# Normalised input projections, four token mixers, and a Winograd-form output projection

A Trainium2 kernel in Tile, and a series of changes to it. Each change is traced through the code, then its result is given.

The kernel normalises 1024 tokens of width 2048, transposes them into high and low float32r halves `xh` and `xl`, and multiplies them with weights split the same way. A first pass, `small`, fills `so` with 264 narrow columns per token block: the B keys and values, the index keys, the `C_KR` columns and eight index-head weights. Most wider projections go to DRAM tiles, four mixers are driven as generator threads, and their gated results go to `y_d`. The output projection runs per 512 columns in `out_unit`, which forms seven block products in PSUM and adds them to the residual tiles `res`. Tensor instructions, and inside `guard` also Activation instructions, keep code order through `manual_schedule`; slots per tag and tracked reads and writes of each tile order other instructions.

## The kernel

This version passes the check below. Parts that the changes do not touch are left out, as marked.

~~~python
import math
from contextlib import ExitStack
import numpy as np
import concourse.bass as bass
import concourse.tile as tile
from concourse import mybir
F32 = mybir.dt.float32
F32R = mybir.dt.float32r
BF16 = mybir.dt.bfloat16
I32 = mybir.dt.int32
AF = mybir.ActivationFunctionType
ALU = mybir.AluOpType
AX = mybir.AxisListType
PSUM = bass.MemoryType.PSUM
P = 128
SEQ = 1024
DM = 2048
KT = DM // P
NB = SEQ // P
EPS = 1e-6
NEG = -1e30
LOW = -3e38
TOPK = 256.0
A_U, A_V, A_Z = 0, 512, 1024
B_Q, B_K, B_IQ, B_IK, B_Z = 1536, 2048, 2176, 2688, 2760
C_Q, C_KR, C_Z = 3272, 3784, 3848
D_Q, D_K, D_V, D_Z = 4360, 4872, 5384, 5896
GA, GB, GC, GD = 0, 512, 1024, 1536
SW = 264
def shape_constants():
# ... lines 31 to 45 left out
    return {"c_t5": t5, "c_band": band, "c_rope": rope, "c_ident": np.eye(P, dtype=f)}
def row_bc(ap, n, off=0):
    return bass.AP(ap.tensor, ap.offset + off, [[0, P], [1, n]])
class Driver:
    def __init__(self):
        self.t = 0.0
        self.threads = []
        self.busy = False
    def spawn(self, gen):
        th = [0.0, gen, None]
        self.threads.append(th)
        return th
    def ready(self, th):
        if th[2] is not None:
            if not th[2]():
                return False
            th[2] = None
        return th[0] <= self.t
    def step(self, th):
        try:
            r = next(th[1])
        except StopIteration:
            return False
        if callable(r):
            th[2] = r
        else:
            th[0] = self.t + (r or 0.0)
        return True
# ... lines 74 to 87 left out
    def until(self, cond):
        while not cond():
            self.pump()
            if not cond():
                self.t += 0.2
# ... lines 93 to 110 left out
def build(tc, i, out, dbg=None):
    nc = tc.nc
    V, A, T, G, S = nc.vector, nc.scalar, nc.tensor, nc.gpsimd, nc.sync
    ctx = ExitStack()
    pool = lambda name, **kw: tc.tile_pool(name=name, bufs=kw.pop("bufs", 1), **kw)
# ... lines 116 to 120 left out
    def dram(name, shape):
        dr[name] = tc.dram_tile(shape, F32, name=name)
        return dr[name]
# ... lines 124 to 148 left out
    def bank():
        return pa.tile([P, 512], F32, tag="sc", name="sc", bufs=3)
    freed = [0.0, 0.0, 0.0]
    def abank(lat):
        while freed[0] > drv.t:
            yield freed[0] - drv.t
        freed.append(drv.t + lat)
        del freed[0]
        return bank()
    def obank():
        return pa.tile([P, 512], F32, tag="po", name="po", bufs=1)
    ident = cp.tile([P, P], F32, name="ident")
    S.dma_start(ident, i["c_ident"])
    iw = cp.tile([P, NB, 8], F32, name="iw")
    def tok(ap, c0, n, m=None):
        v = ap.rearrange("(b p) c -> p b c", p=P)[:, :, c0:c0 + n]
        return v if m is None else v[:, 2 * m:2 * m + 2, :]
    def mm(o, l, r, start, stop):
        n = r.free_size()
        drv.t += n * 1.67e-3 if r.dtype == F32 else max(0.107, n * (0.42e-3 if n >= 256 else 1.67e-3))
        T.matmul(o, l, r, start=start, stop=stop, skip_group_check=True)
    def tr(o, t):
        drv.t += 0.109
        T.transpose(o, t, ident)
    def rsqrt(dst, a, t, V=nc.vector):
        V.tensor_scalar(dst.bitcast(I32), a.bitcast(I32), -0.5, float(0x5F3759DF), op0=ALU.mult, op1=ALU.add)
        for _ in range(3):
            V.tensor_tensor(t, dst, dst, op=ALU.mult)
            if V is G:
                V.tensor_tensor(t, t, a, op=ALU.mult)
                V.tensor_scalar(t, t, -0.5, 1.5, op0=ALU.mult, op1=ALU.add)
                V.tensor_tensor(dst, dst, t, op=ALU.mult)
            else:
                V.scalar_tensor_tensor(t, t, -0.5, a, op0=ALU.mult, op1=ALU.mult)
                V.scalar_tensor_tensor(dst, t, 1.5, dst, op0=ALU.add, op1=ALU.mult)
    def rms_scale(sums, m, d, eps=EPS, eng=None):
        V = eng or nc.vector
        a = sp.tile([P, m], F32, tag="rsa", name="rsa", bufs=2)
        t = sp.tile([P, m], F32, tag="rst", name="rst", bufs=2)
        r = sp.tile([P, m], F32, tag="rsr", name="rsr", bufs=2)
        V.tensor_scalar(a, sums, 1.0 / d, eps, op0=ALU.mult, op1=ALU.add)
        rsqrt(r, a, t, V)
        return r
    def norm_heads(dst, src, sq, m, d, gain):
        ss = sp.tile([P, m], F32, tag="nss", name="nss", bufs=2)
        A.activation(sq, src, AF.Square)
        V.tensor_reduce(ss, sq, axis=AX.X, op=ALU.add)
        r = rms_scale(ss, m, d)
        V.tensor_tensor(dst, src, r.unsqueeze(2).to_broadcast([P, m, d]), op=ALU.mult)
        V.tensor_tensor(dst, dst, gain[:, None, :].to_broadcast([P, m, d]), op=ALU.mult)
    def split(hi, lo, src):
        A.copy(hi, src)
        V.tensor_tensor(lo, src, hi.bitcast(F32), op=ALU.subtract)
    def stack(st, ps):
        split(st[0:64], st[64:128], ps[0:64])
    def stack2(a, b, ps):
        stack(a, ps)
        split(b[64:128], b[0:64], ps[64:128])
    def split_half(hi, lo, ps, a=0):
        r = slice(64 * a, 64 * a + 64)
        split(hi[r], lo[r], ps[r])
    def double(*ts, a=0):
        for t in ts:
            S.dma_start(t[64 - 64 * a:128 - 64 * a].bitcast(F32), t[64 * a:64 * a + 64].bitcast(F32))
    def bias_tables(t):
        jobs = ((i["d_rel_bias"], "c_band", bd_d, 257, 0, 0), (i["t5_bias"], "c_t5", t5_d, 32, 1176, 1568))
        for src, cname, dst, rows, at, o in jobs:
            for n, k0 in enumerate(range(0, rows, P)):
                kn = min(P, rows - k0)
                S.dma_start(t[:kn, at + 392 * n:at + 392 * n + 8], src[k0:k0 + kn])
                S.dma_start(t[:kn, at + 392 * n + 8:at + 392 * n + 392], i[cname][k0:k0 + kn])
        yield
        for src, cname, dst, rows, at, o in jobs:
            ps = bank()
            for n, k0 in enumerate(range(0, rows, P)):
                kn, c = min(P, rows - k0), at + 392 * n
                mm(ps[:8, :384], t[:kn, c:c + 8], t[:kn, c + 8:c + 392], n == 0, k0 + P >= rows)
            A.copy(t[0:8, o:o + 384], ps[:8, :384])
            S.dma_start(dst, t[0:8, o:o + 384])
        yield
    def big(tag, name):
        return tp.tile([P, 4, 512], F32R, tag=tag, name=name, bufs=8)
    xh = [[big("th", "xh") for _ in range(2)] for _ in range(4)]
    xl = [[big("tl", "xl") for _ in range(2)] for _ in range(4)]
    def xtok(t, kk, b):
        return t[kk // 4][b // 4][:, kk % 4, (b % 4) * P:(b % 4 + 1) * P]
    sopool = pool("so", side="right")
    so = sopool.__enter__().tile([P, NB, SW], F32, name="so")
    with pool("pr") as pr:
        swh = pr.tile([P, KT, SW], F32R, name="swh")
        swl = pr.tile([P, KT, SW], F32R, name="swl")
        gb = pr.tile([P, KT, P], F32, name="gb")
        iwr = pr.tile([P, KT, 8], F32, name="iwr")
        def load_sw(k):
            tag, n, ty = (("wr", 2, F32), ("wh", 3, F32R), ("wl", 3, F32R))[k // 2 % 3]
            raw = wp.tile([P, 2, 256], ty, tag=tag, name="sw", bufs=n).bitcast(F32)
            rows = w_in[k * P:(k + 2) * P]
            for c0, n, o in ((B_K, 128, 0), (B_IK, 64, 128), (C_KR, 64, 192)):
                S.dma_start(raw[:, :, o:o + n], rows[:, c0:c0 + n].rearrange("(k p) c -> p k c", p=P))
            return raw
        def split_sw(k, raw):
            hi = swh[:, k:k + 2, 0:256]
            A.copy(hi, raw)
            (V if k in (10, 14) else G).tensor_tensor(swl[:, k:k + 2, 0:256], raw, hi.bitcast(F32), op=ALU.subtract)
        banks = {}
        def small(b, k0=0, k1=KT):
            if k0 == 0:
                banks[b] = pp.tile([P, 512], F32, tag="pp", name="pp", bufs=4)
            po = banks[b]
            for k in range(k0, k1):
                lh, ll = xtok(xh, k, b), xtok(xl, k, b)
                mm(po[:, :SW], lh, swh[:, k], k == 0, False)
                mm(po[:, :SW], lh, swl[:, k], False, False)
                mm(po[:, :SW], ll, swh[:, k], False, k == KT - 1)
            if k1 == KT:
                A.copy(so[:, b], po[:, :SW])
        def load(b):
            xt = pr.tile([P, KT, P], F32, tag="xt", name="xt", bufs=3)
            for q in range(4):
                S.dma_start(xt[:, 4 * q:4 * q + 4],
                            x_d[b * P:(b + 1) * P, q * 512:(q + 1) * 512].rearrange("p (k c) -> p k c", k=4))
            return [xt[:, 4 * q:4 * q + 4] for q in range(4)]
        def sums(x4):
            ss = sp.tile([P, 4], F32, tag="xss", name="xss", bufs=2)
            s1 = sp.tile([P, 1], F32, tag="xs1", name="xs1", bufs=2)
            for q in range(4):
                junk = so[:, NB - 1, 0:256].bitcast(BF16).rearrange("p (k c) -> p k c", k=4)
                A.activation(junk, x4[q], AF.Square, accum_out=ss[:, q:q + 1])
            return x4, ss, s1
        def scale(x4, ss, s1, eng=G):
            V.tensor_reduce(s1, ss, axis=AX.X, op=ALU.add)
            with hi_prio():
                r = rms_scale(s1, 1, DM, eng=eng)
            for q in range(4):
                V.scalar_tensor_tensor(x4[q], x4[q], r[:, 0:1], gb[:, 4 * q:4 * q + 4], op0=ALU.mult, op1=ALU.mult)
            return x4
        def flip(b, x4):
            for q in range(4):
                ps = bank() if q else obank()
                for j in range(4):
                    tr(ps[:, j * P:(j + 1) * P], x4[q][:, j])
                bs = slice((b % 4) * P, (b % 4 + 1) * P)
                split(xh[q][b // 4][:, :, bs], xl[q][b // 4][:, :, bs], ps.rearrange("p (j c) -> p j c", j=4))
        xs = [load(0)]
        S.dma_start(gb, row_bc(i["norm_g"], DM).rearrange("p (k c) -> p k c", k=KT))
        xs.append(load(1))
        S.dma_start(iwr, w_in[:, B_IK + 64:B_IK + 72].rearrange("(k p) c -> p k c", p=P))
        raws = [load_sw(k) for k in range(0, 8, 2)]
        xs.append(load(2))
        raws += [load_sw(k) for k in range(8, KT, 2)]
        guard = tc.manual_schedule(engines={mybir.EngineType.PE, mybir.EngineType.Activation})
        guard.__enter__()
        n0 = sums(xs[0])
        scale(*n0, V)
        n1 = sums(xs[1])
        split(swh[:, :, 256:264], swl[:, :, 256:264], iwr)
        jobs = {0: [], 1: [(0, 0, 8), (1, 0, 8)], 2: [(0, 8, KT), (1, 8, KT)]}
        for b in range(NB):
            flip(b, xs[b])
            if b + 3 < NB:
                xs.append(load(b + 3))
            if b == 0:
                scale(*n1, V)
                for k in range(0, 8, 2):
                    split_sw(k, raws[k // 2])
            if b == 1:
                for k in range(8, KT, 2):
                    split_sw(k, raws[k // 2])
            if b + 2 < NB:
                scale(*sums(xs[b + 2]))
            for j in jobs.get(b, [(b - 1, 0, KT)]):
                small(*j)
        guard.__exit__(None, None, None)
        job = bias_tables(pr.tile([P, KT, P], F32, tag="xt", name="xt", bufs=3).rearrange("p k c -> p (k c)"))
# ... lines 323 to 328 left out
    def edge_mask(pl, n, rows, c0):
        m = pl.tile([P, n], F32, name="em")
        G.memset(m, 0.0)
        G.memset(m[rows, c0:c0 + 64], NEG)
        return m
    def gain_tile(pl, src, d, name, scale=None, off=0):
        t = pl.tile([P, d], F32, name=name)
        S.dma_start(t, row_bc(src, d, off))
        if scale is not None:
            V.tensor_scalar(t, t, scale, None, op0=ALU.mult)
        return t
# ... lines 340 to 342 left out
    def load_w(k, c0):
        early = c0 == B_IQ and k < 4
        with (ExitStack() if early else hi_prio()):
            raw = wp.tile([P, 2, 256], F32, tag="wr", name="wr", bufs=2)
            S.dma_start(raw, w_in[k * P:(k + 2) * P, c0:c0 + 256].rearrange("(k p) c -> p k c", p=P))
            hi = wp.tile([P, 2, 256], F32R, tag="wh", name="wh", bufs=3)
            lo = wp.tile([P, 2, 256], F32R, tag="wl", name="wl", bufs=3)
            A.copy(hi, raw)
            G.tensor_tensor(lo, raw, hi.bitcast(F32), op=ALU.subtract)
        return hi, lo
    def banks4():
        return [pp.tile([P, 512], F32, tag="pp", name="pp", bufs=4) for _ in range(4)]
    def project(c0, evac):
        pss = banks4()
        for k in range(0, KT, 2):
            wh, wl = load_w(k, c0)
            turns = [(kq, b) for kq in range(2) for b in range(NB)]
# ... lines 360 to 372 left out
    def project_t(c0, evac, before=None):
        pss = banks4()
        for k in range(0, KT, 2):
            wh, wl = load_w(k, c0)
            turns = [(kq, j, hf) for kq in range(2) for j in range(2) for hf in range(2)]
            if k in (0, KT - 2):
                turns.sort(key=lambda v: (v[1], v[2], v[0]))
            for kq, j, hf in turns:
                kk = k + kq
                o = pss[2 * j + hf]
                cs = slice(j * P, (j + 1) * P)
                h, l = xh[kk // 4][hf][:, kk % 4], xl[kk // 4][hf][:, kk % 4]
                mm(o, wh[:, kq, cs], h, kk == 0, False)
                mm(o, wh[:, kq, cs], l, False, False)
                mm(o, wl[:, kq, cs], h, False, kk == KT - 1)
                drv.pump()
        if before is not None:
            before()
        for j in range(2):
            for hf in range(2):
                evac(j, hf, pss[2 * j + hf])
    def htile():
        return hp.tile([P, 512], F32, tag="hs", name="hs", bufs=5)
    def ttile():
        return hp.tile([P, 512], F32, tag="ht", name="ht", bufs=1)
    pair = lambda t: t.rearrange("p (b c) -> p b c", b=2)
    def stage(m, ps):
        h = pair(htile())
        with hi_prio():
            A.copy(h, ps)
        return h
    def project_gate(c0, g0):
        for c in range(2):
            def evac(j, hf, ps):
                h = htile()
                with hi_prio():
                    A.activation(h, ps, AF.Tanh, scale=0.5)
                    V.scalar_tensor_tensor(h, h, 1.0, ps, op0=ALU.add, op1=ALU.mult)
                r0 = g0 + 256 * c + P * j
                S.dma_start(sz_d[r0:r0 + P, 512 * hf:512 * hf + 512], h)
            project_t(c0 + 256 * c, evac)
    def project_heads(c0, dst, gain):
        for c in range(2):
            def evac(m, ps):
                h = stage(m, ps)
                if gain is not None:
                    q = pair(ttile())
                    f = lambda t: t.rearrange("p b (h d) -> p (b h) d", d=64)
                    norm_heads(f(h), f(h), f(q), 8, 64, gain)
                S.dma_start(tok(dst, 256 * c, 256, m), h)
            project(c0 + 256 * c, evac)
    def duo(pl, src, c0, n, bufs=1):
        t = pl.tile([P, NB, P], F32, tag="duo", name="duo", bufs=bufs)[:, :, 0:n]
        S.dma_start(t, tok(src, c0, n))
        return t
    def turn(t, f, lat=2.6):
        for hf in range(2):
            ps = yield from abank(lat)
            for j in range(4):
                v = t[:, 4 * hf + j]
                tr(ps[:v.shape[-1], j * P:(j + 1) * P], v)
            f(slice(512 * hf, 512 * hf + 512), ps)
    def softmax(sS, s_lo, pieces, score, add):
        mx = sp.tile([P, 4], F32, tag="mx", name="mx", bufs=6)
        nm = sp.tile([P, 2], F32, tag="nm", name="nm", bufs=6)
# ... lines 438 to 444 left out
        den = sp.tile([P, 2], F32, tag="den", name="den", bufs=6)
# ... lines 446 to 448 left out
    def cut(w):
        return [w] if w <= 512 else [(w // 2 + 127) // P * P, w - (w // 2 + 127) // P * P]
    def runs(s0, end, near):
        out_ = []
        if end - near > s0:
            for w in cut(end - near - s0):
                out_.append((s0, w))
                s0 += w
        if near:
            out_.append((end - near, near))
        return out_
    def skew(pl, src, h):
        g = pl.tile([P, 256], F32, tag="gs", name="gs", bufs=2)
        S.dma_start(g, bass.AP(src.tensor, src.offset + h * P * 384 + 127, [[383, P], [1, 256]]))
        G.memset(g[0:64, 192:256], NEG)
        return g
    def vsplit(pl, v, bufs):
        vs = pl.tile([P, NB, P], F32R, tag="vs", name="vs", bufs=bufs)
        split(vs[:, :, 0:64], vs[:, :, 64:128], v)
        return vs
    def flow(pl, idx, groups, vs, state, fresh):
        yield lambda: state["turned"] == idx
        n, pend = 0, []
        while n < len(groups) or pend:
            if n < len(groups) and state["pend"] < 2:
# ... lines 474 to 477 left out
                ph = pl.tile([P, 512], F32R, tag="ph", name="ph", bufs=2)
                plo = pl.tile([P, 512], F32R, tag="pl", name="pl", bufs=2)
                full = []
                for a, (s, ins, c0) in enumerate(part):
                    for slot, src in enumerate(ins):
                        c = 256 * a + P * slot
                        if src is None:
                            for t in (ph, plo):
                                G.memset(t[:, c:c + P].bitcast(F32), 0.0)
                        else:
                            tr(ps[:, c:c + P], src)
                            full.append(c)
                cs = slice(full[0], full[-1] + P)
                split(ph[:, cs], plo[:, cs], ps[:, cs])
                state["pend"] += 1
                last = max(drv.t + 2.2, pend[-1][0] + 0.9 if pend else 0.0)
                pend.append((last, part, ph, plo))
                n += 2
                if n >= len(groups):
# ... lines 497 to 501 left out
            yield lambda: state["n"] == idx
            at, part, ph, plo = pend.pop(0)
            if fresh:
                at = max(at, state["free"])
            if at > drv.t:
                yield at - drv.t
            if fresh:
                state["po"], state["first"], fresh = obank(), True, False
            for a, (s, ins, c0) in enumerate(part):
                o = state["po"][:, c0:c0 + 256]
                mm(o, vs[:, s], ph[:, 256 * a:256 * a + 256], state["first"], False)
# ... lines 513 to 515 left out
    def gate(pl, row, c0, n):
        z = pl.tile([P, n], F32, tag="z", name="z", bufs=1)
        S.dma_start(z, sz_d[row:row + P, c0:c0 + n])
        return z
    SOFF = {b: sum(P * (c + 1) for c in range(2, b)) for b in range(2, NB + 1)}
    ipool, ikpool, iqpool = pool("ip"), pool("ikk"), pool("iq")
    ip = ipool.__enter__()
    score = ip.tile([P, SOFF[NB]], F32, name="score")
    ik = ikpool.__enter__()
    ikh = ik.tile([P, SEQ], F32R, name="ikh")
    ikl = ik.tile([P, SEQ], F32R, name="ikl")
    with pool("ik") as kp:
        V.tensor_scalar(iw, so[:, :, 256:264], float(8 ** -0.5) * 0.125, None, op0=ALU.mult)
        for _ in turn(so[:, :, 128:192], lambda s, ps: split_half(ikh[:, s], ikl[:, s], ps)):
            pass
        double(ikh, ikl)
        bk_gain = gain_tile(kp, i["b_k_gain"], 64, "bk_gain")
        kn = kp.tile([P, NB, 64], F32, name="kn")
        kq = kp.tile([P, NB, 64], F32, name="kq")
        norm_heads(kn, so[:, :, 0:64], kq, NB, 64, bk_gain)
        S.dma_start(tok(kn_d, 0, 64), kn)
        S.dma_start(tok(bv_d, 0, 64), so[:, :, 64:128])
        S.dma_start(tok(kr_d, 0, 64), so[:, :, 192:256])
    sopool.__exit__(None, None, None)
    for src, dst in ((t5_d, t5_r), (bd_d, bd_r)):
        S.dma_start(dst, bass.AP(src.tensor, src.offset, [[384, 8], [0, P], [1, 384]]))
    iqp = iqpool.__enter__()
    iq_tiles = {}
    def project_iq():
        for c in range(2):
            def evac(j, hf, ps):
                if j == hf == 0:
                    drv.until(lambda: c == 0 or "idx0" in done)
                    for hh in range(4):
                        iq_tiles[4 * c + hh] = iqp.tile([P, SEQ], F32R, tag="iqs", name="iqs", bufs=4)
                s = slice(512 * hf, 512 * hf + 512)
                a, b_ = iq_tiles[4 * c + 2 * j], iq_tiles[4 * c + 2 * j + 1]
                with hi_prio():
                    split(a[0:64, s], a[64:128, s], ps[0:64])
                    split(b_[64:128, s], b_[0:64, s], ps[64:128])
            project_t(B_IQ + 256 * c, evac)
            done.add(("iq", c))
    def index_thread():
        for c in range(2):
            yield lambda: ("iq", c) in done
            yield 3.0
            for b in range(2, NB):
                for hh in range(4):
                    hd = 4 * c + hh
                    s0 = 0
                    for w in cut(P * (b + 1)):
                        ps = yield from abank(1.6)
                        q = iq_tiles[hd][:, b * P:(b + 1) * P]
                        mm(ps[:, :w], q, ikh[:, s0:s0 + w], True, False)
                        mm(ps[:, :w], q, ikl[:, s0:s0 + w], False, True)
                        rl = iqp.tile([P, 512], F32, tag="rl", name="rl", bufs=3)
                        A.activation(rl[:, :w], ps[:, :w], AF.Relu)
                        sc = score[:, SOFF[b] + s0:SOFF[b] + s0 + w]
                        if hd == 0:
                            V.tensor_scalar(sc, rl[:, :w], iw[:, b, hd:hd + 1], None, op0=ALU.mult)
                        else:
                            V.scalar_tensor_tensor(sc, rl[:, :w], iw[:, b, hd:hd + 1], sc, op0=ALU.mult, op1=ALU.add)
                        s0 += w
            done.add("idx%d" % c)
    def topk(ip, maskb):
# ... lines 581 to 583 left out
        cnt = ip.tile([P, nq], F32, name="cnt")
        mi = ip.tile([P, nq], I32, name="mi")
        R = ip.tile([P, nq], I32, name="R")
        cand = ip.tile([P, nq], I32, name="cand")
        need = ip.tile([P, nq], F32, name="need")
        t1 = ip.tile([P, SEQ], BF16, name="t1")
        e1 = ip.tile([P, SEQ], BF16, name="e1")
        cum = ip.tile([P, SEQ], F32, name="cum")
        tq = ip.tile([P, SEQ], BF16, name="tq")
        def count(b, th, op, other=False):
            n = P * (b + 1)
            if other:
                t = tq[:, :n]
                G.tensor_scalar(t, score[:, SOFF[b]:SOFF[b] + n], th, None, op0=op)
                A.activation(t, t, AF.Copy, accum_out=cnt[:, b - 2:b - 1])
                return
            V.tensor_scalar(t1[:, :n], score[:, SOFF[b]:SOFF[b] + n], th, None, op0=op, op1=ALU.add,
                            accum_out=cnt[:, b - 2:b - 1])
# ... lines 602 to 627 left out
    def b_attention(ap, maskb):
        kkh = ap.tile([P, SEQ], F32R, name="kkh")
        kkl = ap.tile([P, SEQ], F32R, name="kkl")
# ... lines 631 to 636 left out
        def unit(idx, hp_, b):
            yield lambda: hp_ in heads and state["scored"] == idx and state["turned"] >= idx - 1
            gs, qs = heads[hp_]
            W = P * (b + 1)
            near = min(W, 256)
            sS = []
            for a in range(2):
                sS.append(ap.tile([P, SEQ], F32, tag="sS", name="sS", bufs=4))
                if b >= 2:
                    gm = ap.tile([P, 256], F32, tag="gm", name="gm", bufs=2)
# ... lines 647 to 649 left out
                def score_(ps, s0, w):
                    q = qs[a][:, b * P:(b + 1) * P]
                    mm(ps, q, kkh[:, s0:s0 + w], True, False)
                    mm(ps, q, kkl[:, s0:s0 + w], False, True)
                def add_(s0, w):
                    return gm[:, 256 - w:] if s0 + w == W else maskb[:, SOFF[b] + s0:SOFF[b] + s0 + w]
# ... lines 656 to 660 left out
            if b % 2:
# ... lines 662 to 664 left out
                t = ap.tile([P, 512], F32, tag="yt", name="yt", bufs=1)[0:64]
                y = ap.tile([P, 256], F32, tag="y", name="y", bufs=1)
# ... lines 667 to 677 left out
        def setup(hp_):
            nat = duo(ap, qb_d, P * hp_, P)
            gs = [skew(ap, t5_r, 2 * hp_ + a) for a in range(2)]
            yield 3.5 if hp_ else 10.0
            yield lambda: state["scored"] >= 8 * hp_
            qs = [ap.tile([P, SEQ], F32R, tag="qs", name="qs", bufs=2) for _ in range(2)]
            yield from turn(nat, lambda s, ps: stack2(qs[0][:, s], qs[1][:, s], ps), 4.0)
            yield 2.0
            heads[hp_] = (gs, qs)
# ... lines 687 to 693 left out
    def d_attention(ap):
# ... lines 695 to 697 left out
        def unit(idx, h, m):
# ... lines 699 to 702 left out
            for b in blocks:
                t = ap.tile([P, 640], F32, tag="sS", name="sS", bufs=4)
                lo, end = P * max(0, b - 4), P * (b + 1)
                near = min(end, 256)
                def score_(ps, s0, w):
                    q = qs[:, b * P:(b + 1) * P]
                    mm(ps, q, kh[:, s0:s0 + w], True, False)
                    mm(ps, q, kl[:, s0:s0 + w], False, True)
                def add_(s0, w):
                    if s0 + w == end:
                        return g[:, 256 - w:]
                    return cm[:, 0:w] if b >= 4 else cm[:, 64:64 + w]
# ... lines 715 to 726 left out
            if m % 2:
# ... lines 728 to 730 left out
                z = ap.tile([P, 512], F32, tag="z", name="z", bufs=1)
                S.dma_start(z[r0:r0 + 64], sz_d[row:row + 64, c0:c0 + 512])
                t = ap.tile([P, 512], F32, tag="yt", name="yt", bufs=1)[0:64]
                y = ap.tile([P, 512], F32, tag="y", name="y", bufs=1)
# ... lines 735 to 741 left out
        def setup(hp_):
# ... lines 743 to 746 left out
            kh = [ap.tile([P, SEQ], F32R, tag="kh", name="kh", bufs=2) for _ in range(2)]
            kl = [ap.tile([P, SEQ], F32R, tag="kl", name="kl", bufs=2) for _ in range(2)]
            def halves(s, ps):
                for a in range(2):
                    split_half(kh[a][:, s], kl[a][:, s], ps, a)
# ... lines 752 to 756 left out
            qs = [ap.tile([P, SEQ], F32R, tag="qs", name="qs", bufs=2) for _ in range(2)]
# ... lines 758 to 772 left out
    def lora():
        with pool("lw") as lp, ExitStack() as lctx:
            rope = lp.tile([P, NB, 64], F32, name="rope")
            S.dma_start(rope, i["c_rope"].rearrange("(b p) c -> p b c", p=P))
            lg = lp.tile([P, 4], F32, name="lg")
            S.dma_start(lg[:, 0:3], i["c_qa_gain"].rearrange("o (k p) -> p (o k)", p=P))
            S.dma_start(lg[:, 3:4], i["c_kva_gain"].rearrange("o p -> p o"))
            qkg = lp.tile([P, 2, 192], F32, name="qkg")
# ... lines 781 to 783 left out
            qwh = lp.tile([P, 3, 768], F32R, name="qwh")
            qwl = lp.tile([P, 3, 768], F32R, name="qwl")
            kwh = lp.tile([P, 1024], F32R, name="kwh")
            kwl = lp.tile([P, 1024], F32R, name="kwl")
            with pool("lr") as lr:
                for k in range(4):
                    raw = lr.tile([P, 1024], F32, tag="lraw", name="lraw", bufs=2)
# ... lines 791 to 801 left out
            def pre(b):
                yield lambda: len(got) + 2 > b
                rows = slice(b * P, (b + 1) * P)
                cn = lp.tile([P, 512], F32, tag="cn", name="cn", bufs=2)
                S.dma_start(cn, cl_d[rows])
                ss = sp.tile([P, 2], F32, tag="xss", name="xss", bufs=2)
# ... lines 808 to 818 left out
                ch = lp.tile([P, 4, P], F32R, tag="ch", name="ch", bufs=2)
                cl = lp.tile([P, 4, P], F32R, tag="cl", name="cl", bufs=2)
# ... lines 821 to 823 left out
            def main(b):
# ... lines 825 to 829 left out
                qk = lp.tile([P, 8, 192], F32, tag="qk", name="qk", bufs=2)
                S.dma_start(qk[:, 4, 128:192], kr_d[rows])
                vs = lp.tile([P, 4, P], F32, tag="vs", name="vs", bufs=1)
# ... lines 833 to 852 left out
                sq = lp.tile([P, 4, 192], F32, tag="sq", name="sq", bufs=1)
                s8 = sp.tile([P, 8], F32, tag="nss", name="nss", bufs=2)
# ... lines 855 to 867 left out
                t4 = lp.tile([P, 256], F32, tag="t4", name="t4", bufs=1).rearrange("p (h d) -> p h d", d=32)
# ... lines 869 to 879 left out
    def c_attention(ap):
        state = {"n": 0, "scored": 0, "turned": 0, "pend": 0, "free": 0.0}
        cm = edge_mask(ap, 576, slice(0, 64), 512)
        def nat(col):
            t = ap.tile([P, NB, 192], F32, tag="nat", name="nat", bufs=1)
            S.dma_start(t, tok(qk_d, col, 192))
            return t
        def big1(name):
            return ap.tile([P, SEQ], F32R, tag=name, name=name, bufs=1)
        def unit(idx, h, b):
            yield lambda: h in heads and state["scored"] == idx and state["turned"] >= idx - 2
            qnh, qnl, qrs, knh, knl, krh, krl, v = heads[h]
            W = P * (b + 1)
            sS = ap.tile([P, SEQ], F32, tag="sS", name="sS", bufs=3)
            def score_(ps, s0, w):
                qsl, ksl = slice(b * P, (b + 1) * P), slice(s0, s0 + w)
                mm(ps, qnh[:, qsl], knh[:, ksl], True, False)
                mm(ps, qnh[:, qsl], knl[:, ksl], False, False)
                mm(ps, qnl[:, qsl], knh[:, ksl], False, False)
                mm(ps, qrs[:, qsl], krh[:, ksl], False, False)
                mm(ps, qrs[:, qsl], krl[:, ksl], False, True)
            def add_(s0, w):
                return cm[:, 576 - w:576] if s0 + w == W else cm[:, 0:w]
# ... lines 903 to 907 left out
            while t0 <= b or pend:
                if t0 <= b and state["pend"] < 2:
# ... lines 910 to 913 left out
                    pT = ap.tile([P, 512], F32, tag="pT", name="pT", bufs=2)
# ... lines 915 to 937 left out
            if b % 4 == 3:
# ... lines 939 to 941 left out
                y = ap.tile([P, 512], F32, tag="y", name="y", bufs=1)
# ... lines 943 to 946 left out
        def setup(h):
# ... lines 948 to 960 left out
            v = ap.tile([P, NB, P], F32, tag="v", name="v", bufs=1)
# ... lines 962 to 971 left out
    def a_mix(ap):
        vg = ap.tile([P, 512], F32, name="vg")
        S.dma_start(vg, row_bc(i["a_v_gain"], 512))
        bs = ap.tile([P, 512], F32, name="bs")
        S.dma_start(bs, row_bc(i["a_bs"], 512))
        ws = ap.tile([P, 4, P], F32, name="ws")
        S.dma_start(ws, i["a_ws"].rearrange("g i j -> i g j"))
        wT = ap.tile([P, 4, P], F32, name="wT")
# ... lines 980 to 986 left out
        def unit(b):
            rows = slice(b * P, (b + 1) * P)
            vt, ut = (ap.tile([P, 512], F32, tag=n, name=n, bufs=3) for n in ("vt", "ut"))
# ... lines 990 to 992 left out
            ss = sp.tile([P, 2], F32, tag="xss", name="xss", bufs=2)
            junk = ap.tile([P, 512], BF16, tag="junk", name="junk")
# ... lines 995 to 1001 left out
            t = ap.tile([P, 512], F32, tag="gt", name="gt", bufs=2)
# ... lines 1003 to 1006 left out
    def mixers():
# ... lines 1008 to 1011 left out
        maskb = mpool.__enter__().tile([P, SOFF[NB]], BF16, name="maskb")
# ... lines 1013 to 1036 left out
    def gelu2(ps, r):
        t, h = r(ttile()), r(htile())
        with hi_prio():
            A.copy(h, ps)
        A.activation(t, h, AF.Square)
        V.tensor_scalar(t, t, 0.044715, 1.0, op0=ALU.mult, op1=ALU.add)
        V.tensor_tensor(t, t, h, op=ALU.mult)
        A.activation(t, t, AF.Tanh, scale=math.sqrt(2.0 / math.pi))
        V.scalar_tensor_tensor(h, t, 1.0, h, op0=ALU.add, op1=ALU.mult)
        return h
# ... lines 1047 to 1052 left out
    for c in range(2):
        def evac(m, ps):
            S.dma_start(tok(cl_d, 256 * c, 256, m), stage(m, ps))
        project(C_Q + 256 * c, evac)
    done.add("cq")
# ... lines 1058 to 1062 left out
    for c in range(2):
        def evac(m, ps):
            S.dma_start(tok(av_d, 256 * c, 256, m), gelu2(ps, pair))
        project(A_V + 256 * c, evac)
    for c in range(2):
        def evac(j, hf, ps):
            r0 = 256 * c + P * j
            S.dma_start(ug_d[r0:r0 + P, 512 * hf:512 * hf + 512], gelu2(ps, lambda t: t))
# ... lines 1071 to 1073 left out
    for c in range(2):
        def evac(j, hf, ps):
            r0, cs = 256 * c + P * j, slice(512 * hf, 512 * hf + 512)
            t = yp.tile([P, 512], F32, tag="ug", name="ug", bufs=4)
            S.dma_start(t, ug_d[r0:r0 + P, cs])
            h = htile()
            with hi_prio():
                A.activation(h, ps, AF.Tanh, scale=0.5)
                V.scalar_tensor_tensor(h, h, 1.0, ps, op0=ALU.add, op1=ALU.mult)
                V.tensor_tensor(h, h, t, op=ALU.mult)
            S.dma_start(y_d[GA + r0:GA + r0 + P, cs], h)
        def before():
            nonlocal yp
            if yp is None:
                drv.until(lambda: "am" in done and not drv.threads)
                yp = yctx.enter_context(pool("yp"))
        project_t(A_Z + 256 * c, evac, before)
    A11, S2, S1, S3, A12, A22, S4 = (0, 0), (0, 1), (0, 2), (0, 3), (1, 0), (1, 1), (1, 2)
    op = ctx.enter_context(pool("op", side="right"))
    slots = {}
    def split_y(kt, at, src):
        split(slots[kt][at[0]][0][:, at[1]], slots[kt][at[0]][1][:, at[1]], src)
    def load_y(g, kt):
        t = op.tile([P, SEQ], F32, tag="ys", name="ys", bufs=3)
        S.dma_start(t, y_d[512 * g + P * kt:512 * g + P * (kt + 1)])
        return t
    def prepare(g1, g2, part):
        for kt in range(4):
            slots.setdefault(kt, {})[part] = (big("th", "yh"), big("tl", "yl"))
            with hi_prio():
                r = load_y(g2, kt)
                a12, a22 = r[:, 0:512], r[:, 512:1024]
                if part == 0:
                    q = load_y(g1, kt)
                    a11, a21 = q[:, 0:512], q[:, 512:1024]
                    split_y(kt, A11, a11)
                    V.tensor_tensor(a22, a21, a22, op=ALU.add)
                    V.tensor_tensor(a12, a22, a11, op=ALU.subtract)
                    split_y(kt, S2, a12)
                    split_y(kt, S1, a22)
                    V.tensor_tensor(a21, a11, a21, op=ALU.subtract)
                    split_y(kt, S3, a21)
                else:
                    split_y(kt, A12, a12)
                    split_y(kt, A22, a22)
                    for t in slots[kt][0]:
                        V.tensor_tensor(a12, a12, t[:, S2[1]].bitcast(F32), op=ALU.subtract)
                    split_y(kt, S4, a12)
    def load_wo(g, h, c0):
        t = op.tile([P, 2, 512], F32, tag="wo", name="wo", bufs=6)
        r0 = 512 * g + 256 * h
        S.dma_start(t, w_out[r0:r0 + 256, c0:c0 + 512].rearrange("(k p) c -> p k c", p=P))
        return t[:, :, 0:256], t[:, :, 256:512]
    def split_w(src):
        hi = wp.tile([P, 2, 256], F32R, tag="wh", name="wh", bufs=3)
        lo = wp.tile([P, 2, 256], F32R, tag="wl", name="wl", bufs=3)
        A.copy(hi, src)
        G.tensor_tensor(lo, src, hi.bitcast(F32), op=ALU.subtract)
        return hi, lo
    def product(pss, at, ws, start):
        for h in range(2):
            wh, wl = ws[h]
            turns = [(kq, j) for kq in range(2) for j in range(4)]
            if h == 1:
                turns.sort(key=lambda v: (v[1] // 2, v[0], v[1]))
            for kq, j in turns:
                yh, yl = (t[:, at[1], j * P:(j + 1) * P] for t in slots[2 * h + kq][at[0]])
                o = pss[j // 2][:, 256 * (j % 2):256 * (j % 2) + 256]
                mm(o, yh, wh[:, kq], start and h == kq == 0 and j % 2 == 0, False)
                mm(o, yh, wl[:, kq], False, False)
                mm(o, yl, wh[:, kq], False, False)
    def rows_of(t, jp):
        return slice(512 * t + 256 * jp, 512 * t + 256 * jp + 256)
    def out_unit(g1, g2, c0, src, dst, rp):
        cs = slice(c0, c0 + 512)
        ks1 = [load_wo(g1, h, c0) for h in range(2)]
        ks2 = [load_wo(g2, h, c0) for h in range(2)]
        res = {}
        for jp in range(2):
            for t in range(2):
                res[t, jp] = rp.tile([P, 2, 512], F32, tag="xr", name="xr", bufs=4)
                S.dma_start(res[t, jp], src[rows_of(t, jp), cs].rearrange("(j p) c -> p j c", p=P))
        ws = {}
        with hi_prio():
            ws["b11"] = [split_w(b11) for b11, _ in ks1]
            t2 = []
            for (b11, b12), (_, b22) in zip(ks1, ks2):
                t2.append(op.tile([P, 2, 256], F32, tag="t2", name="t2", bufs=2))
                V.tensor_tensor(b11, b12, b11, op=ALU.subtract)
                V.tensor_tensor(t2[-1], b22, b11, op=ALU.subtract)
            ws["t2"] = [split_w(t) for t in t2]
            ws["t1"] = [split_w(b11) for b11, _ in ks1]
            for (_, b12), (_, b22) in zip(ks1, ks2):
                V.tensor_tensor(b12, b22, b12, op=ALU.subtract)
            ws["t3"] = [split_w(b12) for _, b12 in ks1]
            ws["b21"] = [split_w(b21) for b21, _ in ks2]
            for (b21, _), t in zip(ks2, t2):
                V.tensor_tensor(b21, b21, t, op=ALU.subtract)
            ws["t4"] = [split_w(b21) for b21, _ in ks2]
            ws["b22"] = [split_w(b22) for _, b22 in ks2]
        X, Y = ([pp.tile([P, 512], F32, tag="pp", name="pp", bufs=4) for _ in range(2)] for _ in range(2))
        Z = [bank() for _ in range(2)]
        f = lambda t: t.rearrange("p (j c) -> p j c", j=2)
        def add(t, n, pss):
            for jp in range(2):
                o = res[t, jp][:, :, 256 * n:256 * n + 256]
                V.tensor_tensor(o, o, f(pss[jp]), op=ALU.add)
        product(X, A11, ws["b11"], True)
        for jp in range(2):
            p1 = rp.tile([P, 512], F32, tag="p1", name="p1", bufs=2)
            A.copy(p1, X[jp])
            for t, n in ((0, 1), (1, 1), (1, 0)):
                o = res[t, jp][:, :, 256 * n:256 * n + 256]
                V.tensor_tensor(o, o, f(p1), op=ALU.add)
        product(Y, S2, ws["t2"], True)
        add(0, 1, Y)
        product(Z, S1, ws["t1"], True)
        add(1, 1, Z)
        product(Y, S3, ws["t3"], False)
        add(1, 1, Y)
        product(X, A12, ws["b21"], False)
        add(0, 0, X)
        product(Y, A22, ws["t4"], False)
        add(1, 0, Y)
        product(Z, S4, ws["b22"], False)
        add(0, 1, Z)
        for jp in range(2):
            for t in range(2):
                S.dma_start(dst[rows_of(t, jp), cs].rearrange("(j p) c -> p j c", p=P), res[t, jp])
    for n, (g1, g2) in enumerate(((1, 3), (2, 0))):
        for part in range(2):
            prepare(g1, g2, part)
        if n == 0:
            yctx.close()
            hctx.close()
            rp = ctx.enter_context(pool("rp"))
        for c in range(4):
            out_unit(g1, g2, 512 * c, x_d if n == 0 else pt_d, pt_d if n == 0 else out, rp)
    if dbg is not None:
        for k, v in dbg.items():
            S.dma_start(v, dr[k])
    ctx.close()
_SHAPES = {
    "x": (1024, 2048), "t5_bias": (32, 8), "norm_g": (1, 2048), "w_in": (2048, 6408), "a_v_gain": (1, 512),
    "a_ws": (4, 128, 128), "a_bs": (4, 128), "b_q_gain": (1, 64), "b_k_gain": (1, 64), "c_qa_gain": (1, 384),
    "c_kva_gain": (1, 128), "c_w_qb": (384, 768), "c_w_kvb": (128, 1024), "c_q_gain": (1, 192),
    "c_k_gain": (1, 192), "d_q_gain": (1, 64), "d_k_gain": (1, 64), "d_rel_bias": (257, 8), "w_out": (2048, 2048),
}
def trace(nc, aps, out, dbg=None):
    with tile.TileContext(nc, schedule_with_timeline_sim=True) as tc:
        with tc.manual_schedule(engines={mybir.EngineType.PE}):
            build(tc, aps, out, dbg)
def kernel(**inputs):
# ... lines 1227 to 1232 left out
    for name, a in given.items():
        arrays[f"in_{name}"] = a
        aps[name] = nc.dram_tensor(f"in_{name}", a.shape, mybir.dt.from_np(a.dtype), kind="ExternalInput").ap()
    out = nc.dram_tensor("out_0", (SEQ, DM), F32, kind="ExternalOutput").ap()
    trace(nc, aps, out)
    r = run_bass_kernel_spmd(nc, [arrays], core_ids=[0])
    return r.results[0]["out_0"].reshape(1, SEQ, DM)
~~~

## The check

Each version is built for the chip and then run in the instruction-level simulator with its race detector on. The run must end, and the outputs must be finite and agree with the reference within bounds. A version can fail by a data race (a PSUM bank conflict among them), a semaphore race, a deadlock, NaN or inf, wrong values, a read of memory that it has not written, or a refusal by the build. The simulator fills memory that was never written with NaN and refuses most reads of bytes that still belong to an earlier tile. Tile gives a tile its slot at its first write; tiles of one tag take their slots in the order in which the code first writes them, while other ready work may be reordered; a deadlock over slots is found when the kernel is built.

## Change 1, to the kernel above

This one passes the check and is taken as given; some later changes start from it.

~~~diff
--- before.py
+++ after.py
@@ -1092,7 +1092,8 @@
     op = ctx.enter_context(pool("op", side="right"))
     slots = {}
     def split_y(kt, at, src):
-        split(slots[kt][at[0]][0][:, at[1]], slots[kt][at[0]][1][:, at[1]], src)
+        hi, lo = (t[:, at[1]] for t in slots[kt][at[0]])
+        split(hi, lo, src)
     def load_y(g, kt):
         t = op.tile([P, SEQ], F32, tag="ys", name="ys", bufs=3)
         S.dma_start(t, y_d[512 * g + P * kt:512 * g + P * (kt + 1)])
~~~

## Change 2, to the kernel above

~~~diff
--- before.py
+++ after.py
@@ -238,18 +238,19 @@
         swh = pr.tile([P, KT, SW], F32R, name="swh")
         swl = pr.tile([P, KT, SW], F32R, name="swl")
         gb = pr.tile([P, KT, P], F32, name="gb")
-        iwr = pr.tile([P, KT, 8], F32, name="iwr")
         def load_sw(k):
             tag, n, ty = (("wr", 2, F32), ("wh", 3, F32R), ("wl", 3, F32R))[k // 2 % 3]
             raw = wp.tile([P, 2, 256], ty, tag=tag, name="sw", bufs=n).bitcast(F32)
             rows = w_in[k * P:(k + 2) * P]
-            for c0, n, o in ((B_K, 128, 0), (B_IK, 64, 128), (C_KR, 64, 192)):
-                S.dma_start(raw[:, :, o:o + n], rows[:, c0:c0 + n].rearrange("(k p) c -> p k c", p=P))
-            return raw
+            rkr = pr.tile([P, 2, 64], F32, tag="kr", name="kr", bufs=7)
+            for t, c0, n in ((raw[:, :, 0:128], B_K, 128), (raw[:, :, 128:200], B_IK, 72), (rkr, C_KR, 64)):
+                S.dma_start(t, rows[:, c0:c0 + n].rearrange("(k p) c -> p k c", p=P))
+            return raw[:, :, 0:200], rkr
         def split_sw(k, raw):
-            hi = swh[:, k:k + 2, 0:256]
-            A.copy(hi, raw)
-            (V if k in (10, 14) else G).tensor_tensor(swl[:, k:k + 2, 0:256], raw, hi.bitcast(F32), op=ALU.subtract)
+            for src, c in zip(raw, (slice(0, 200), slice(200, SW))):
+                hi = swh[:, k:k + 2, c]
+                A.copy(hi, src)
+                (V if k in (10, 14) else G).tensor_tensor(swl[:, k:k + 2, c], src, hi.bitcast(F32), op=ALU.subtract)
         banks = {}
         def small(b, k0=0, k1=KT):
             if k0 == 0:
@@ -289,20 +290,27 @@
                     tr(ps[:, j * P:(j + 1) * P], x4[q][:, j])
                 bs = slice((b % 4) * P, (b % 4 + 1) * P)
                 split(xh[q][b // 4][:, :, bs], xl[q][b // 4][:, :, bs], ps.rearrange("p (j c) -> p j c", j=4))
+        flat = so.rearrange("p b c -> p (b c)")
+        rows4, pick = flat[0:4, 0:512], flat[0:4, 512:1024].rearrange("p (q c) -> p q c", q=4)
+        S.dma_start(rows4, i["norm_g"].rearrange("o (q c) -> (o q) c", q=4))
         xs = [load(0)]
-        S.dma_start(gb, row_bc(i["norm_g"], DM).rearrange("p (k c) -> p k c", k=KT))
+        raws = [load_sw(k) for k in range(0, 8, 2)]
         xs.append(load(1))
-        S.dma_start(iwr, w_in[:, B_IK + 64:B_IK + 72].rearrange("(k p) c -> p k c", p=P))
-        raws = [load_sw(k) for k in range(0, 8, 2)]
+        raws += [load_sw(k) for k in range(8, KT, 2)]
         xs.append(load(2))
-        raws += [load_sw(k) for k in range(8, KT, 2)]
         guard = tc.manual_schedule(engines={mybir.EngineType.PE, mybir.EngineType.Activation})
         guard.__enter__()
+        V.tensor_copy(pick, ident[0:4, 0:4].unsqueeze(2).to_broadcast([4, 4, P]))
+        for q in range(4):
+            ps = pp.tile([P, 512], F32, tag="pp", name="pp", bufs=4)
+            mm(ps, pick[:, q], rows4, True, True)
+            V.tensor_copy(gb[:, 4 * q:4 * q + 4], ps.rearrange("p (k c) -> p k c", k=4))
         n0 = sums(xs[0])
+        for k in range(0, 8, 2):
+            split_sw(k, raws[k // 2])
         scale(*n0, V)
         n1 = sums(xs[1])
-        split(swh[:, :, 256:264], swl[:, :, 256:264], iwr)
-        jobs = {0: [], 1: [(0, 0, 8), (1, 0, 8)], 2: [(0, 8, KT), (1, 8, KT)]}
+        jobs = {0: [(0, 0, 8)], 1: [(1, 0, 8)], 2: [(0, 8, KT), (1, 8, KT)]}
         for b in range(NB):
             flip(b, xs[b])
             if b + 3 < NB:
@@ -535,7 +543,7 @@
         norm_heads(kn, so[:, :, 0:64], kq, NB, 64, bk_gain)
         S.dma_start(tok(kn_d, 0, 64), kn)
         S.dma_start(tok(bv_d, 0, 64), so[:, :, 64:128])
-        S.dma_start(tok(kr_d, 0, 64), so[:, :, 192:256])
+        S.dma_start(tok(kr_d, 0, 64), so[:, :, 200:264])
     sopool.__exit__(None, None, None)
     for src, dst in ((t5_d, t5_r), (bd_d, bd_r)):
         S.dma_start(dst, bass.AP(src.tensor, src.offset, [[384, 8], [0, P], [1, 384]]))
~~~

The change loads the `iw` weights with the `B_IK` columns, moves the `C_KR` columns to 200:264, builds `gb` by matmul, and adds an earlier `split_sw` pass. Two things are to be checked: whether each slice of `so` read after `small` matches the new column layout, and whether the `raws` tiles stay valid through every `split_sw` call, given the slots of `wr` and `kr`.

`load_sw` now fills `raw[:, :, 128:200]` from `B_IK` with 72 columns, so the eight index-head weights sit at 192:200. `split_sw` puts `raw` into columns 0:200 of `swh` and `swl`, and `rkr` into `slice(200, SW)`. `small` therefore leaves the head weights in `so` at 192:200 and `C_KR` at 200:264. The store to `kr_d` reads 200:264 and matches. The line `V.tensor_scalar(iw, so[:, :, 256:264], ...)` is unchanged, and 256:264 is now columns 56:64 of `C_KR`.

Tag `wr` serves k = 0, 6, 12 from two slots, and `kr` serves eight tiles from seven. The `raw` tile for k = 12 and the `rkr` tile for k = 14 wait for those of k = 0, whose last reader is the second `split_sw` pass at `b == 0`. That pass needs nothing from them, and it rewrites the same values before `small(0, 0, 8)`. The tiles stay valid.

The first place breaks. `index_thread` scales every rectified score of blocks 2 to 7 by `iw`, so `score` ranks keys by finite but wrong weights, and the selection changes the output.

Verdict: it gives wrong values.

Result: the version gave wrong values.

~~~text
output 0 (1, 1024, 2048): relative error 1.019e-01 (under 2e-2 is asked for); farthest at (0, 600, 668): 1.643514633178711 for 3.69333553314209
~~~

## Change 3, to the kernel above

~~~diff
--- before.py
+++ after.py
@@ -238,18 +238,19 @@
         swh = pr.tile([P, KT, SW], F32R, name="swh")
         swl = pr.tile([P, KT, SW], F32R, name="swl")
         gb = pr.tile([P, KT, P], F32, name="gb")
-        iwr = pr.tile([P, KT, 8], F32, name="iwr")
         def load_sw(k):
             tag, n, ty = (("wr", 2, F32), ("wh", 3, F32R), ("wl", 3, F32R))[k // 2 % 3]
             raw = wp.tile([P, 2, 256], ty, tag=tag, name="sw", bufs=n).bitcast(F32)
             rows = w_in[k * P:(k + 2) * P]
-            for c0, n, o in ((B_K, 128, 0), (B_IK, 64, 128), (C_KR, 64, 192)):
-                S.dma_start(raw[:, :, o:o + n], rows[:, c0:c0 + n].rearrange("(k p) c -> p k c", p=P))
-            return raw
+            rkr = pr.tile([P, 2, 64], F32, tag="kr", name="kr", bufs=7)
+            for t, c0, n in ((raw[:, :, 0:128], B_K, 128), (raw[:, :, 128:200], B_IK, 72), (rkr, C_KR, 64)):
+                S.dma_start(t, rows[:, c0:c0 + n].rearrange("(k p) c -> p k c", p=P))
+            return raw[:, :, 0:200], rkr
         def split_sw(k, raw):
-            hi = swh[:, k:k + 2, 0:256]
-            A.copy(hi, raw)
-            (V if k in (10, 14) else G).tensor_tensor(swl[:, k:k + 2, 0:256], raw, hi.bitcast(F32), op=ALU.subtract)
+            for src, c in zip(raw, (slice(0, 200), slice(200, SW))):
+                hi = swh[:, k:k + 2, c]
+                A.copy(hi, src)
+                (V if k in (10, 14) else G).tensor_tensor(swl[:, k:k + 2, c], src, hi.bitcast(F32), op=ALU.subtract)
         banks = {}
         def small(b, k0=0, k1=KT):
             if k0 == 0:
@@ -289,28 +290,33 @@
                     tr(ps[:, j * P:(j + 1) * P], x4[q][:, j])
                 bs = slice((b % 4) * P, (b % 4 + 1) * P)
                 split(xh[q][b // 4][:, :, bs], xl[q][b // 4][:, :, bs], ps.rearrange("p (j c) -> p j c", j=4))
+        flat = so.rearrange("p b c -> p (b c)")
+        rows4, pick = flat[0:4, 0:512], flat[0:4, 512:1024].rearrange("p (q c) -> p q c", q=4)
+        S.dma_start(rows4, i["norm_g"].rearrange("o (q c) -> (o q) c", q=4))
         xs = [load(0)]
-        S.dma_start(gb, row_bc(i["norm_g"], DM).rearrange("p (k c) -> p k c", k=KT))
+        raws = [load_sw(k) for k in range(0, 8, 2)]
         xs.append(load(1))
-        S.dma_start(iwr, w_in[:, B_IK + 64:B_IK + 72].rearrange("(k p) c -> p k c", p=P))
-        raws = [load_sw(k) for k in range(0, 8, 2)]
+        raws += [load_sw(k) for k in range(8, KT, 2)]
         xs.append(load(2))
-        raws += [load_sw(k) for k in range(8, KT, 2)]
         guard = tc.manual_schedule(engines={mybir.EngineType.PE, mybir.EngineType.Activation})
         guard.__enter__()
+        V.tensor_copy(pick, ident[0:4, 0:4].unsqueeze(2).to_broadcast([4, 4, P]))
+        for q in range(4):
+            ps = pp.tile([P, 512], F32, tag="pp", name="pp", bufs=4)
+            mm(ps, pick[:, q], rows4, True, True)
+            V.tensor_copy(gb[:, 4 * q:4 * q + 4], ps.rearrange("p (k c) -> p k c", k=4))
         n0 = sums(xs[0])
+        for k in range(0, 8, 2):
+            split_sw(k, raws[k // 2])
         scale(*n0, V)
         n1 = sums(xs[1])
-        split(swh[:, :, 256:264], swl[:, :, 256:264], iwr)
-        jobs = {0: [], 1: [(0, 0, 8), (1, 0, 8)], 2: [(0, 8, KT), (1, 8, KT)]}
+        jobs = {0: [(0, 0, 8)], 1: [(1, 0, 8)], 2: [(0, 8, KT), (1, 8, KT)]}
         for b in range(NB):
             flip(b, xs[b])
             if b + 3 < NB:
                 xs.append(load(b + 3))
             if b == 0:
                 scale(*n1, V)
-                for k in range(0, 8, 2):
-                    split_sw(k, raws[k // 2])
             if b == 1:
                 for k in range(8, KT, 2):
                     split_sw(k, raws[k // 2])
@@ -525,7 +531,7 @@
     ikh = ik.tile([P, SEQ], F32R, name="ikh")
     ikl = ik.tile([P, SEQ], F32R, name="ikl")
     with pool("ik") as kp:
-        V.tensor_scalar(iw, so[:, :, 256:264], float(8 ** -0.5) * 0.125, None, op0=ALU.mult)
+        V.tensor_scalar(iw, so[:, :, 192:200], float(8 ** -0.5) * 0.125, None, op0=ALU.mult)
         for _ in turn(so[:, :, 128:192], lambda s, ps: split_half(ikh[:, s], ikl[:, s], ps)):
             pass
         double(ikh, ikl)
@@ -535,7 +541,7 @@
         norm_heads(kn, so[:, :, 0:64], kq, NB, 64, bk_gain)
         S.dma_start(tok(kn_d, 0, 64), kn)
         S.dma_start(tok(bv_d, 0, 64), so[:, :, 64:128])
-        S.dma_start(tok(kr_d, 0, 64), so[:, :, 192:256])
+        S.dma_start(tok(kr_d, 0, 64), so[:, :, 200:264])
     sopool.__exit__(None, None, None)
     for src, dst in ((t5_d, t5_r), (bd_d, bd_r)):
         S.dma_start(dst, bass.AP(src.tensor, src.offset, [[384, 8], [0, P], [1, 384]]))
~~~

The change reorders the small projection's columns with `iw` at 192:200 and `C_KR` at 200:264, builds `gb` by matmul, and moves the first `split_sw` pass earlier. Two things are to be checked: whether the eighth `kr` and third `wr` tiles can get slots without a circular wait, and whether all readers of `so` use the columns where `small` now puts their data.

Tag `kr` has seven slots for eight tiles, and `wr` has two for k = 0, 6, 12; `wh` and `wl` hold their three and two tiles outright. The k = 12 `raw` tile and the k = 14 `rkr` tile wait for the k = 0 tiles, whose only reader is `split_sw(0, ...)`. On Activation, kept in code order by `guard`, only the four squares of `xs[0]` precede its copies. Neither waiting tile is read before `b == 1`, so no circle forms. `jobs` touches planes 0 to 7 of `swh` until `b == 2`, after both passes.

The columns of `so` are now `B_K` 0:128, index keys 128:192, head weights 192:200, `C_KR` 200:264. The readers take 0:64, 64:128, 128:192, then 192:200 for `iw` and 200:264 for `kr_d`; each matches.

`rows4` and `pick` borrow blocks 0 to 3 of `so`; their tracked reads precede the copies by which `small` overwrites them. Slice `pick[:, q]` selects row q of `rows4` for all 128 partitions, so `gb` holds the gains as before.

Verdict: it passes the check.

Result: the version passed the check.

## Change 4, on top of change 1

~~~diff
--- before.py
+++ after.py
@@ -535,7 +535,7 @@
         norm_heads(kn, so[:, :, 0:64], kq, NB, 64, bk_gain)
         S.dma_start(tok(kn_d, 0, 64), kn)
         S.dma_start(tok(bv_d, 0, 64), so[:, :, 64:128])
-        S.dma_start(tok(kr_d, 0, 64), so[:, :, 192:256])
+        S.dma_start(tok(kr_d, 0, 64), so[:, :, 200:264])
     sopool.__exit__(None, None, None)
     for src, dst in ((t5_d, t5_r), (bd_d, bd_r)):
         S.dma_start(dst, bass.AP(src.tensor, src.offset, [[384, 8], [0, P], [1, 384]]))
@@ -1088,7 +1088,7 @@
                 drv.until(lambda: "am" in done and not drv.threads)
                 yp = yctx.enter_context(pool("yp"))
         project_t(A_Z + 256 * c, evac, before)
-    A11, S2, S1, S3, A12, A22, S4 = (0, 0), (0, 1), (0, 2), (0, 3), (1, 0), (1, 1), (1, 2)
+    A11, S2, S1, A12, S3, A22, S4 = (0, 0), (0, 1), (0, 2), (0, 3), (1, 0), (1, 1), (1, 2)
     op = ctx.enter_context(pool("op", side="right"))
     slots = {}
     def split_y(kt, at, src):
@@ -1101,25 +1101,30 @@
     def prepare(g1, g2, part):
         for kt in range(4):
             slots.setdefault(kt, {})[part] = (big("th", "yh"), big("tl", "yl"))
-            with hi_prio():
+        with hi_prio():
+            if part == 0:
+                for kt in range(4):
+                    q, r = load_y(g1, kt), load_y(g2, kt)
+                    a11, a21, a12, a22 = q[:, 0:512], q[:, 512:1024], r[:, 0:512], r[:, 512:1024]
+                    split_y(kt, A11, a11)
+                    V.tensor_tensor(a22, a21, a22, op=ALU.add)
+                    V.tensor_tensor(a11, a22, a11, op=ALU.subtract)
+                    split_y(kt, S2, a11)
+                    split_y(kt, S1, a22)
+                    split_y(kt, A12, a12)
+                return
+            for kt in range(4):
+                q = load_y(g1, kt)
+                V.tensor_tensor(q[:, 0:512], q[:, 0:512], q[:, 512:1024], op=ALU.subtract)
+                split_y(kt, S3, q[:, 0:512])
+            for kt in range(4):
                 r = load_y(g2, kt)
                 a12, a22 = r[:, 0:512], r[:, 512:1024]
-                if part == 0:
-                    q = load_y(g1, kt)
-                    a11, a21 = q[:, 0:512], q[:, 512:1024]
-                    split_y(kt, A11, a11)
-                    V.tensor_tensor(a22, a21, a22, op=ALU.add)
-                    V.tensor_tensor(a12, a22, a11, op=ALU.subtract)
-                    split_y(kt, S2, a12)
-                    split_y(kt, S1, a22)
-                    V.tensor_tensor(a21, a11, a21, op=ALU.subtract)
-                    split_y(kt, S3, a21)
-                else:
-                    split_y(kt, A12, a12)
-                    split_y(kt, A22, a22)
-                    for t in slots[kt][0]:
-                        V.tensor_tensor(a12, a12, t[:, S2[1]].bitcast(F32), op=ALU.subtract)
-                    split_y(kt, S4, a12)
+                split_y(kt, A22, a22)
+                V.tensor_tensor(a12, a12, a22, op=ALU.subtract)
+                for t in slots[kt][1]:
+                    V.tensor_tensor(a12, a12, t[:, S3[1]].bitcast(F32), op=ALU.add)
+                split_y(kt, S4, a12)
     def load_wo(g, h, c0):
         t = op.tile([P, 2, 512], F32, tag="wo", name="wo", bufs=6)
         r0 = 512 * g + 256 * h
@@ -1145,7 +1150,7 @@
                 mm(o, yl, wh[:, kq], False, False)
     def rows_of(t, jp):
         return slice(512 * t + 256 * jp, 512 * t + 256 * jp + 256)
-    def out_unit(g1, g2, c0, src, dst, rp):
+    def out_unit(g1, g2, c0, src, dst, rp, last):
         cs = slice(c0, c0 + 512)
         ks1 = [load_wo(g1, h, c0) for h in range(2)]
         ks2 = [load_wo(g2, h, c0) for h in range(2)]
@@ -1164,16 +1169,16 @@
                 V.tensor_tensor(t2[-1], b22, b11, op=ALU.subtract)
             ws["t2"] = [split_w(t) for t in t2]
             ws["t1"] = [split_w(b11) for b11, _ in ks1]
+            ws["b21"] = [split_w(b21) for b21, _ in ks2]
             for (_, b12), (_, b22) in zip(ks1, ks2):
                 V.tensor_tensor(b12, b22, b12, op=ALU.subtract)
             ws["t3"] = [split_w(b12) for _, b12 in ks1]
-            ws["b21"] = [split_w(b21) for b21, _ in ks2]
             for (b21, _), t in zip(ks2, t2):
                 V.tensor_tensor(b21, b21, t, op=ALU.subtract)
             ws["t4"] = [split_w(b21) for b21, _ in ks2]
             ws["b22"] = [split_w(b22) for _, b22 in ks2]
         X, Y = ([pp.tile([P, 512], F32, tag="pp", name="pp", bufs=4) for _ in range(2)] for _ in range(2))
-        Z = [bank() for _ in range(2)]
+        Z, W = [bank() for _ in range(2)], [bank(), obank()]
         f = lambda t: t.rearrange("p (j c) -> p j c", j=2)
         def add(t, n, pss):
             for jp in range(2):
@@ -1190,17 +1195,26 @@
         add(0, 1, Y)
         product(Z, S1, ws["t1"], True)
         add(1, 1, Z)
+        product(X, A12, ws["b21"], False)
+        add(0, 0, X)
         product(Y, S3, ws["t3"], False)
         add(1, 1, Y)
-        product(X, A12, ws["b21"], False)
-        add(0, 0, X)
-        product(Y, A22, ws["t4"], False)
         add(1, 0, Y)
+        product(W, A22, ws["t4"], True)
+        add(1, 0, W)
         product(Z, S4, ws["b22"], False)
+        def store(t, jp, n0, n1):
+            cs = slice(c0 + 256 * n0, c0 + 256 * n1)
+            S.dma_start(dst[rows_of(t, jp), cs].rearrange("(j p) c -> p j c", p=P),
+                        res[t, jp][:, :, 256 * n0:256 * n1])
+        for jp in range(2):
+            store(1, jp, 0, 2)
+        if last:
+            for jp in range(2):
+                store(0, jp, 0, 1)
         add(0, 1, Z)
         for jp in range(2):
-            for t in range(2):
-                S.dma_start(dst[rows_of(t, jp), cs].rearrange("(j p) c -> p j c", p=P), res[t, jp])
+            store(0, jp, int(last), 2)
     for n, (g1, g2) in enumerate(((1, 3), (2, 0))):
         for part in range(2):
             prepare(g1, g2, part)
@@ -1209,7 +1223,7 @@
             hctx.close()
             rp = ctx.enter_context(pool("rp"))
         for c in range(4):
-            out_unit(g1, g2, 512 * c, x_d if n == 0 else pt_d, pt_d if n == 0 else out, rp)
+            out_unit(g1, g2, 512 * c, x_d if n == 0 else pt_d, pt_d if n == 0 else out, rp, n == 1 and c == 3)
     if dbg is not None:
         for k, v in dbg.items():
             S.dma_start(v, dr[k])
~~~

The change reorders the output products, gives the `A22` product its own banks `W`, derives `S4` from `S3`, splits the stores, and writes `kr_d` from columns 200:264 of `so`. Two things are to be checked: whether `a12 - a22` plus both halves of `S3` equals the `S4` that the products need, and whether columns 200:264 of `so` hold the `C_KR` projection.

In the version it starts from, `S2` is A21 + A22 - A11 and `S4` is A12 - `S2`, which equals A12 - A22 + (A11 - A21). The new `prepare` reloads `q`, forms A11 - A21 and stores it as `S3` at (1, 0). For `S4` it subtracts `a22` from `a12`, then adds plane `S3[1]` of both tiles in `slots[kt][1]`, the high and low halves. The sum is the same, so this place holds.

`load_sw` still places columns by `(B_K, 128, 0), (B_IK, 64, 128), (C_KR, 64, 192)`, and the head weights still go to `swh[:, :, 256:264]`. After `small`, `so` holds `C_KR` at 192:256 and the head weights at 256:264. The store `S.dma_start(tok(kr_d, 0, 64), so[:, :, 200:264])` therefore sends `C_KR` columns 8:64, shifted down by eight, followed by the eight head weights.

`main` loads `kr_d` into `qk[:, 4, 128:192]`. All 64 key entries are written and finite, but each stands for another feature, so the C attention scores and the output are wrong.

Verdict: it gives wrong values.

Result: the version gave wrong values.

~~~text
output 0 (1, 1024, 2048): relative error 4.723e-01 (under 2e-2 is asked for); farthest at (0, 525, 1023): -3.900545120239258 for 8.594860076904297
~~~

## Change 5, on top of change 1

~~~diff
--- before.py
+++ after.py
@@ -1088,7 +1088,7 @@
                 drv.until(lambda: "am" in done and not drv.threads)
                 yp = yctx.enter_context(pool("yp"))
         project_t(A_Z + 256 * c, evac, before)
-    A11, S2, S1, S3, A12, A22, S4 = (0, 0), (0, 1), (0, 2), (0, 3), (1, 0), (1, 1), (1, 2)
+    A11, S2, S1, A12, S3, A22, S4 = (0, 0), (0, 1), (0, 2), (0, 3), (1, 0), (1, 1), (1, 2)
     op = ctx.enter_context(pool("op", side="right"))
     slots = {}
     def split_y(kt, at, src):
@@ -1101,25 +1101,30 @@
     def prepare(g1, g2, part):
         for kt in range(4):
             slots.setdefault(kt, {})[part] = (big("th", "yh"), big("tl", "yl"))
-            with hi_prio():
+        with hi_prio():
+            if part == 0:
+                for kt in range(4):
+                    q, r = load_y(g1, kt), load_y(g2, kt)
+                    a11, a21, a12, a22 = q[:, 0:512], q[:, 512:1024], r[:, 0:512], r[:, 512:1024]
+                    split_y(kt, A11, a11)
+                    V.tensor_tensor(a22, a21, a22, op=ALU.add)
+                    V.tensor_tensor(a11, a22, a11, op=ALU.subtract)
+                    split_y(kt, S2, a11)
+                    split_y(kt, S1, a22)
+                    split_y(kt, A12, a12)
+                return
+            for kt in range(4):
+                q = load_y(g1, kt)
+                V.tensor_tensor(q[:, 0:512], q[:, 0:512], q[:, 512:1024], op=ALU.subtract)
+                split_y(kt, S3, q[:, 0:512])
+            for kt in range(4):
                 r = load_y(g2, kt)
                 a12, a22 = r[:, 0:512], r[:, 512:1024]
-                if part == 0:
-                    q = load_y(g1, kt)
-                    a11, a21 = q[:, 0:512], q[:, 512:1024]
-                    split_y(kt, A11, a11)
-                    V.tensor_tensor(a22, a21, a22, op=ALU.add)
-                    V.tensor_tensor(a12, a22, a11, op=ALU.subtract)
-                    split_y(kt, S2, a12)
-                    split_y(kt, S1, a22)
-                    V.tensor_tensor(a21, a11, a21, op=ALU.subtract)
-                    split_y(kt, S3, a21)
-                else:
-                    split_y(kt, A12, a12)
-                    split_y(kt, A22, a22)
-                    for t in slots[kt][0]:
-                        V.tensor_tensor(a12, a12, t[:, S2[1]].bitcast(F32), op=ALU.subtract)
-                    split_y(kt, S4, a12)
+                split_y(kt, A22, a22)
+                V.tensor_tensor(a12, a12, a22, op=ALU.subtract)
+                for t in slots[kt][1]:
+                    V.tensor_tensor(a12, a12, t[:, S3[1]].bitcast(F32), op=ALU.add)
+                split_y(kt, S4, a12)
     def load_wo(g, h, c0):
         t = op.tile([P, 2, 512], F32, tag="wo", name="wo", bufs=6)
         r0 = 512 * g + 256 * h
@@ -1145,7 +1150,7 @@
                 mm(o, yl, wh[:, kq], False, False)
     def rows_of(t, jp):
         return slice(512 * t + 256 * jp, 512 * t + 256 * jp + 256)
-    def out_unit(g1, g2, c0, src, dst, rp):
+    def out_unit(g1, g2, c0, src, dst, rp, last):
         cs = slice(c0, c0 + 512)
         ks1 = [load_wo(g1, h, c0) for h in range(2)]
         ks2 = [load_wo(g2, h, c0) for h in range(2)]
@@ -1164,16 +1169,16 @@
                 V.tensor_tensor(t2[-1], b22, b11, op=ALU.subtract)
             ws["t2"] = [split_w(t) for t in t2]
             ws["t1"] = [split_w(b11) for b11, _ in ks1]
+            ws["b21"] = [split_w(b21) for b21, _ in ks2]
             for (_, b12), (_, b22) in zip(ks1, ks2):
                 V.tensor_tensor(b12, b22, b12, op=ALU.subtract)
             ws["t3"] = [split_w(b12) for _, b12 in ks1]
-            ws["b21"] = [split_w(b21) for b21, _ in ks2]
             for (b21, _), t in zip(ks2, t2):
                 V.tensor_tensor(b21, b21, t, op=ALU.subtract)
             ws["t4"] = [split_w(b21) for b21, _ in ks2]
             ws["b22"] = [split_w(b22) for _, b22 in ks2]
         X, Y = ([pp.tile([P, 512], F32, tag="pp", name="pp", bufs=4) for _ in range(2)] for _ in range(2))
-        Z = [bank() for _ in range(2)]
+        Z, W = [bank() for _ in range(2)], [bank(), obank()]
         f = lambda t: t.rearrange("p (j c) -> p j c", j=2)
         def add(t, n, pss):
             for jp in range(2):
@@ -1190,17 +1195,26 @@
         add(0, 1, Y)
         product(Z, S1, ws["t1"], True)
         add(1, 1, Z)
+        product(X, A12, ws["b21"], False)
+        add(0, 0, X)
         product(Y, S3, ws["t3"], False)
         add(1, 1, Y)
-        product(X, A12, ws["b21"], False)
-        add(0, 0, X)
-        product(Y, A22, ws["t4"], False)
         add(1, 0, Y)
+        product(W, A22, ws["t4"], True)
+        add(1, 0, W)
         product(Z, S4, ws["b22"], False)
+        def store(t, jp, n0, n1):
+            cs = slice(c0 + 256 * n0, c0 + 256 * n1)
+            S.dma_start(dst[rows_of(t, jp), cs].rearrange("(j p) c -> p j c", p=P),
+                        res[t, jp][:, :, 256 * n0:256 * n1])
+        for jp in range(2):
+            store(1, jp, 0, 2)
+        if last:
+            for jp in range(2):
+                store(0, jp, 0, 1)
         add(0, 1, Z)
         for jp in range(2):
-            for t in range(2):
-                S.dma_start(dst[rows_of(t, jp), cs].rearrange("(j p) c -> p j c", p=P), res[t, jp])
+            store(0, jp, int(last), 2)
     for n, (g1, g2) in enumerate(((1, 3), (2, 0))):
         for part in range(2):
             prepare(g1, g2, part)
@@ -1209,7 +1223,7 @@
             hctx.close()
             rp = ctx.enter_context(pool("rp"))
         for c in range(4):
-            out_unit(g1, g2, 512 * c, x_d if n == 0 else pt_d, pt_d if n == 0 else out, rp)
+            out_unit(g1, g2, 512 * c, x_d if n == 0 else pt_d, pt_d if n == 0 else out, rp, n == 1 and c == 3)
     if dbg is not None:
         for k, v in dbg.items():
             S.dma_start(v, dr[k])
~~~

The change reorders the output products, moves `A12` and `S3` between slot parts, derives `S4` from `S3`, gives the `A22` product its own banks `W`, and splits the stores. Two things are to be checked: whether `W` can take its `sc` and `po` slots while `Z` is still held, and whether `a12 - a22` plus both halves of `S3` equals the required `S4`.

`bank()` draws on tag `sc` with three slots and `obank()` on `po` with one. In a call, `product(Z, S1, ...)` first writes two `sc` banks; `product(W, A22, ...)` later takes the third `sc` bank and the `po` bank. `W` thus needs no release of `Z`, and the next call's banks wait only for this call's adds. With `True`, the first matmul of each even `j` clears its bank; the Trainium skill's "PSUM — Partial Sum Buffer" says unflagged matmuls overwrite where bits are clear, which covers the odd `j` half.

The required `S4` is A12 - `S2` with `S2` = A21 + A22 - A11. The new code forms `a12 - a22` and adds plane `S3[1]` = 0 of both tiles in `slots[kt][1]`, the halves of A11 - A21. The two expressions agree.

`Y`, holding the `S2` and `S3` products, is added to (1, 1) and (1, 0); `W` then completes (1, 0). `split_w` calls follow the new product order, and `b21` is split before `t` is subtracted from it. Every `store` follows the last add to its columns.

Verdict: it passes the check.

Result: the version passed the check.
